# A hybrid sequence block with HGRN, S5 and attention branches

A Trainium2 kernel in Tile, and a series of changes to it. Each change is traced through the code, then its result is given.

The kernel normalises 512 rows of width 2048, transposes them into a channel-major pair `hT_hi` and `hT_lo`, and projects that pair into an S5 branch, an attention branch and an HGRN branch. Each projection product is three TensorE matmuls over high and low parts, accumulated in the PSUM pools `ps` and `sm`, while ScalarE and VectorE evacuate and combine the results. The branches are Python generators whose steps are interleaved by strings such as `"rfrfrf"`, so program order is set by how many times each one is advanced. Gates and projected tensors are parked in DRAM tiles by `keep` and brought back by `fetch`, then merged into `mer`, multiplied by `w_out` and normalised again. Semaphores come from tracked tile accesses, slots are shared by tag, and `tc.keep_in_program_order` pins a few instructions to the order in which they are written.

## The inputs

The reference program's inputs, by name, type and shape:

~~~text
x: float32 [1, 512, 2048]
norm_g: float32 [1, 2048]
w_in: float32 [1, 2048, 16392]
b_gate: float32 [1, 6144]
fox_bf: float32 [1, 8]
hg_lb: float32 [1, 1024]
hg_norm_g: float32 [1, 1024]
s5_a_re: float32 [1, 64, 64]
s5_a_im: float32 [1, 64, 64]
s5_log_dt: float32 [1, 64]
s5_b_re: float32 [1, 64, 64, 16]
s5_b_im: float32 [1, 64, 64, 16]
s5_c_re: float32 [1, 64, 16, 64]
s5_c_im: float32 [1, 64, 16, 64]
s5_d: float32 [1, 1024]
s5_w_glu: float32 [1, 1024, 2048]
w_br_a: float32 [1, 1024, 2048]
w_br_b: float32 [1, 1024, 2048]
w_br_c: float32 [1, 1024, 2048]
w_out: float32 [1, 2048, 2048]
final_g: float32 [2048]
~~~

## The kernel

This version passes the check below. Parts that the changes do not touch are left out, as marked.

~~~python
import math
from contextlib import ExitStack
import concourse.bass as bass
import concourse.tile as tile
from concourse import mybir
from concourse._compat import with_exitstack
F32 = mybir.dt.float32
F32R = mybir.dt.float32r
BF16 = mybir.dt.bfloat16
I32 = mybir.dt.int32
U8 = mybir.dt.uint8
AF = mybir.ActivationFunctionType
ALU = mybir.AluOpType
MULT, ADD, SUB, MAX, MIN = ALU.mult, ALU.add, ALU.subtract, ALU.max, ALU.min
P = 128
T = 512
NT = T // P
D = 2048
KD = D // P
W = 1024
KW = W // P
H = 8
EPS = 1e-6
CHUNK = 64
NCH = T // CHUNK
K2, T2 = KD // 2, T // 2
LEVELS = (1, 2, 4, 8, 16, 32, 64)
NPAIR = 32
QP = 4
NQ = NPAIR // QP
L = 4
NC = T // L
AHEAD = 200
NEG = -1.0e30
MAGIC = 12582912.0
# ... lines 36 to 41 left out
PI_CLAMP = 3.1415925
GELU_S = math.sqrt(2.0 / math.pi)
@with_exitstack
def hybrid_kernel(ctx: ExitStack, tc: tile.TileContext, a: dict, out: bass.AP, dbg=None):
    nc = tc.nc
    V, S, G, TE = nc.vector, nc.scalar, nc.gpsimd, nc.tensor
    tt, ts, stt = V.tensor_tensor, V.tensor_scalar, V.scalar_tensor_tensor
    const = ctx.enter_context(tc.tile_pool(name="const", bufs=1))
    wp = ctx.enter_context(tc.tile_pool(name="wp", bufs=2))
    ps = ctx.enter_context(tc.tile_pool(name="ps", bufs=4, space=bass.MemoryType.PSUM))
    sm = ctx.enter_context(tc.tile_pool(name="sm", bufs=4, space=bass.MemoryType.PSUM))
    def acc(name):
        return ps.tile([P, 512], F32, tag="acc", name=name)
    def small(name):
        return sm.tile([P, 512], F32, tag="small", name=name)
    def load_const(key, shape, dt=F32, pool=const):
        t = pool.tile(shape, dt, name=key + "_t")
        nc.gpsimd.dma_start(t, a[key])
        return t
    early = {}
    def split(src, hi, lo):
        S.copy(hi, src)
        tt(lo, src, hi.bitcast(F32), SUB)
    def stream(key, g, k0, nk, n, dst=None):
        if (key, g, k0) in early:
            return early.pop((key, g, k0))
        with tc.high_priority(offset=AHEAD):
            raw = wp.tile([P, nk, n], F32, tag="wraw", name="wraw", bufs=3)
            nc.sync.dma_start(raw, a[key][g][:, k0 * n:(k0 + nk) * n].rearrange("p (k n) -> p k n", k=nk))
            if dst is None:
                hi = wp.tile([P, nk, n], F32R, tag="whi", name="whi", bufs=2)
                lo = wp.tile([P, nk, n], F32R, tag="wlo", name="wlo", bufs=2)
# ... lines 74 to 76 left out
        return hi, lo
    def mm3(o, wh, wl, mh, ml, first, last, swap=False):
        if swap:
            wh, wl, mh, ml = mh, ml, wh, wl
        for i, (l_, r_) in enumerate(((wh, mh), (wh, ml), (wl, mh))):
            TE.matmul(o, l_, r_, start=first and i == 0, stop=last and i == 2)
    def proj_cm(key, g, nk_all, mh, ml, mk=acc, n=256, order=None):
        step = 1024 // n
        outs = [mk(f"{key}{g}_{c}") for c in range(n // P)]
        order = order or range(0, nk_all, step)
        for k0 in order:
            hi, lo = stream(key, g, k0, step, n)
            for c, o in enumerate(outs):
                cs = slice(c * P, (c + 1) * P)
                for k in range(step):
                    mm3(o, hi[:, k, cs], lo[:, k, cs], mh(k0 + k), ml(k0 + k),
                        k0 == order[0] and k == 0, k0 == order[-1] and k == step - 1)
        return outs
    def proj_tm(key, g, nk_all, sh, sl, n, mk=acc, step=4):
        outs = [mk(f"{key}{g}_{t}") for t in range(NT)]
        for k0 in range(0, nk_all, step):
            hi, lo = stream(key, g, k0, step, n)
            for t, o in enumerate(outs):
                for k in range(step):
                    mm3(o[:, :n], hi[:, k, :], lo[:, k, :], sh(k0 + k, t), sl(k0 + k, t),
                        k0 + k == 0, k0 + k == nk_all - 1, swap=True)
        return outs
    def rsqrt(pool, o, x, n):
        r = pool.tile([P, n], F32, tag="rsq_r", name="rsq_r")
        t = pool.tile([P, n], F32, tag="rsq_t", name="rsq_t")
        S.activation(r, x, AF.Ln)
        S.activation(r, r, AF.Exp, scale=-0.5)
        tt(t, r, r, MULT)
        tt(t, t, x, MULT)
        ts(t, t, -0.5, 1.5, MULT, ADD)
        tt(o, r, t, MULT)
    def cmul(o_r, o_i, a_r, a_i, b_r, b_i, t1, t2):
        tt(t1, a_r, b_r, MULT)
        tt(t2, a_i, b_i, MULT)
        tt(o_r, t1, t2, SUB)
        tt(t1, a_r, b_i, MULT)
        tt(t2, a_i, b_r, MULT)
        tt(o_i, t1, t2, ADD)
    def use_ln_exp():
        tc.keep_in_program_order(S.preload_act_table_set("natural_log_exp_and_others"))
    ident = const.tile([P, P], F32, name="ident")
    nc.scalar.dma_start(ident, a["c_ident"])
    ones = const.tile([P, P], F32, name="ones")
    V.memset(ones, 1.0)
    use_ln_exp()
    L_, R_ = "left", "right"
    def pool(name, side):
        cm = tc.tile_pool(name=name, bufs=1, side=side)
        return cm.__enter__(), lambda: cm.__exit__(None, None, None)
    par = const.tile([P, 3, NPAIR], F32, name="par")
    nc.scalar.dma_start(par, a["s5_par"])
    dcol = const.tile([32, NPAIR], F32, name="dcol")
    nc.scalar.dma_start(dcol, a["s5_dskip"])
    bg = const.tile([P, 3, KD], F32, name="bg")
    hp = ctx.enter_context(tc.tile_pool(name="hp", bufs=1))
    dp = ctx.enter_context(tc.tile_pool(name="dp", bufs=1, space=bass.MemoryType.DRAM))
    hT_hi = hp.tile([P, KD, T], F32R, tag="h0", name="hT_hi")
    hT_lo = hp.tile([P, KD, T], F32R, tag="h1", name="hT_lo")
    tf, end_tf = pool("tf", R_)
    T_hi = [tf.tile([P, K2, T2], F32R, name=f"T_hi{i}") for i in range(4)]
    T_lo = [tf.tile([P, K2, T2], F32R, name=f"T_lo{i}") for i in range(4)]
    xp, end_xp = pool("xp", R_)
    ng = const.tile([P, KD], F32, name="ng")
    xs = xp.tile([P, NT, D], F32, name="xs")
    with tc.high_priority():
        for t in range(NT):
            nc.sync.dma_start(xs[:, t], a["x"][t * P:(t + 1) * P, :])
    nc.scalar.dma_start(ng, a["norm_g"])
    sums = [xp.tile([P, 1], F32, name=f"ss{t}") for t in range(NT)]
    def square(t):
        tc.keep_in_program_order(
            S.activation(T_lo[t].rearrange("p k t -> p (k t)"), xs[:, t], AF.Square, accum_out=sums[t]))
    square(0)
    for t in range(NT):
        if t + 1 < NT:
            square(t + 1)
        ss = sums[t]
        rs = xp.tile([P, 1], F32, name="rs", bufs=NT)
        ts(ss, ss, 1.0 / D, EPS, MULT, ADD)
        rsqrt(xp, rs, ss, 1)
        for q in range(4):
            sl = slice(q * 512, (q + 1) * 512)
            last = ts(xs[:, t, sl], xs[:, t, sl], rs, None, MULT)
    tc.keep_in_program_order(last)
    for k in (0, K2):
        raw = wp.tile([P, 4, 256], F32, tag="wraw", name="wraw", bufs=3)
        tc.keep_in_program_order(nc.sync.dma_start(
            raw, a["w_sg"][0][:, k * 256:(k + 4) * 256].rearrange("p (k n) -> p k n", k=4)))
        hi = wp.tile([P, 4, 256], F32R, tag="whi", name="whi", bufs=2)
        lo = wp.tile([P, 4, 256], F32R, tag="wlo", name="wlo", bufs=2)
        tc.keep_in_program_order(S.copy(hi, raw))
        tc.keep_in_program_order(tt(lo, raw, hi.bitcast(F32), SUB))
        early["w_sg", 0, k] = hi, lo
    def b_half(k, l):
        return xs[:, 2 * l:2 * l + 2, k * P:(k + 1) * P]
    for k in [k0 + d for k0 in (0, 4) for d in (*range(4), *range(K2, K2 + 4))]:
        pt = small("pt")
        for t in range(NT):
            TE.transpose(pt[:, t * P:(t + 1) * P], xs[:, t, k * P:(k + 1) * P], ident)
        hi = S.activation(hT_hi[:, k], pt, AF.Copy, scale=ng[:, k:k + 1])
        lo = stt(hT_lo[:, k], pt, ng[:, k:k + 1], hT_hi[:, k].bitcast(F32), MULT, SUB)
        if k == 0:
            tc.keep_in_program_order(hi)
            tc.keep_in_program_order(lo)
        S.activation(xs[:, :, k * P:(k + 1) * P], pt.rearrange("p (t n) -> p t n", t=NT), AF.Copy,
                     scale=ng[:, k:k + 1])
    def h_sums():
        tp = lambda v: v.rearrange("p (l n) -> p l n", l=2)
        for k in range(K2):
            b11, b12, b21, b22 = (b_half(k + K2 * j, l) for j in range(2) for l in range(2))
            t1, t2, t3, t4 = ts_ = [xp.tile([P, T2], F32, name=f"t{i}") for i in range(4)]
            for o, x, y in ((t1, b12, b11), (t3, b22, b12), (t2, b22, tp(t1)), (t4, tp(t2), b21)):
                tt(tp(o), x, y, SUB)
            for i, t_ in enumerate(ts_):
                S.copy(T_hi[i][:, k], t_)
                tt(T_lo[i][:, k], t_, T_hi[i][:, k].bitcast(F32), SUB)
    def hh(k):
        return hT_hi[:, k, :]
    def hl(k):
        return hT_lo[:, k, :]
    def hth(k, t):
        return hT_hi[:, k, t * P:(t + 1) * P]
    def htl(k, t):
        return hT_lo[:, k, t * P:(t + 1) * P]
    kept = {}
    def keep(key, g, t_):
        d = kept[key, g] = dp.tile([P, 2, T], F32, name=f"keep_{key}{g}")
        nc.scalar.dma_start(d.rearrange("p i t -> p (i t)"), t_)
    def fetch(pl, key, g, i=None, tag="kept", bufs=2):
        with tc.high_priority(offset=AHEAD):
            t_ = pl.tile([P, 2, T] if i is None else [P, T], F32, tag=tag, name=tag, bufs=bufs)
            nc.gpsimd.dma_start(t_, kept[key, g] if i is None else kept[key, g][:, i])
        return t_
    def silu2(key, g, z, o):
        for c in range(2):
            th = gw.tile([P, T], F32, name="th")
            S.activation(th, z[c], AF.Tanh, scale=0.5)
            stt(o[:, c], th, 1.0, z[c], ADD, MULT)
        keep(key, g, o.rearrange("p c t -> p (c t)"))
    def gate(n, g, z):
        for c in range(2):
            d = 2 * g + c
            S.activation(z[:, c], z[:, c], AF.Tanh, scale=0.5, bias=bg[:, "abc".index(n), d:d + 1])
        keep("mg" + n, g, z.rearrange("p c t -> p (c t)"))
    gw, end_gw = pool("gw", L_)
    for g in range(3):
        z = gw.tile([P, 2, T], F32, tag="z", name="z", bufs=2)
        silu2("sg", g, proj_cm("w_sg", g, KD, hh, hl, order=(0, 8, 4, 12)), z)
        if g == 0:
            h_sums()
    end_xp()
    nc.scalar.dma_start(bg, a["b_gate"])
    tc.keep_in_program_order(ts(bg, bg, 0.5, None, MULT))
    sw, end_sw = pool("sw", R_)
    count = {"form": 0, "prod": 0}
    def strassen(key, g, n=256, slots=False):
        def bh(j, l):
            ks, tl_ = slice(j * K2, (j + 1) * K2), slice(l * T2, (l + 1) * T2)
            return hT_hi[:, ks, tl_], hT_lo[:, ks, tl_]
        a_ = {}
        gt = G.tensor_tensor
        def raw(i, j):
            if j not in a_:
                a_[j] = t_ = sw.tile([P, K2 * 256], F32, name="raw", bufs=3)
                if n == 256:
                    nc.sync.dma_start(t_, a[key][g][:, j * K2 * 256:(j + 1) * K2 * 256])
                    t_ = t_.rearrange("p (k i n) -> p i k n", i=2, n=P)
                else:
                    t_ = t_.rearrange("p (i k n) -> p i k n", i=2, n=P)
                    for b in range(2):
                        nc.sync.dma_start(t_[:, b], a[key][2 * g + b][:, j * K2 * P:(j + 1) * K2 * P]
                                          .rearrange("p (k n) -> p k n", n=P))
                a_[j] = t_
            return a_[j][:, i]
        def sum_(n, x, y, op, o=None):
            a_[n] = wp.tile([P, K2, P], F32, tag="wraw", name=n, bufs=3) if o is None else o
            gt(a_[n], x, y, op)
        def form(n):
            if n == "s2":
                sum_("s1", raw(1, 0), raw(1, 1), ADD)
                sum_("s2", a_["s1"], raw(0, 0), SUB)
            elif n == "s3":
                sum_("s3", raw(0, 0), raw(1, 0), SUB)
            elif n == "s4":
                sum_("s4", raw(0, 1), a_["s2"], SUB, a_["s2"])
# ... lines 267 to 270 left out
            hi = pl.tile([P, K2, P], F32R, tag="whi", name="whi", bufs=nb)
            lo = pl.tile([P, K2, P], F32R, tag="wlo", name="wlo", bufs=nb)
            split(src, hi, lo)
            return hi, lo
        def prod(n, b):
            with tc.high_priority(offset=AHEAD):
                hi, lo = form(n)
            count["prod"] += 1
            o = (acc if count["prod"] % 2 else small)("r")[:, :T2]
            for k in range(K2):
                mm3(o, hi[:, k], lo[:, k], b[0][:, k], b[1][:, k], k == 0, k == K2 - 1)
            return o
        def tf_(i):
            return T_hi[i], T_lo[i]
        def half(nm):
            return sw.tile([P, T2], F32, tag=nm, name=nm)
        p1, u2, u3 = half("p1"), half("u2"), half("u3")
        o = gw.tile([P, 2, T], F32, tag="z", name="z", bufs=2)
        def end(i, l, x, y, op):
            if slots:
                d = o[:, i].rearrange("p (t c) -> p c t", t=L)[:, l * (NC // 2):(l + 1) * (NC // 2)]
                x, y = (v.rearrange("p (c t) -> p c t", t=L) for v in (x, y))
            else:
                d = o[:, i, l * T2:(l + 1) * T2]
            tt(d, x, y, op)
# ... lines 296 to 321 left out
    def s5_gen(sp, y_s):
        N = NPAIR
        def tl(nm, shape=None, **kw):
            return sp.tile(shape or [P, N], F32, name=nm, **kw)
        Z = [tl(f"Z{i}", [P, QP, L, 2, 16]) for i in range(2)]
        CA = [tl(f"CA{i}", [P, QP, L + 1, 2, 16]) for i in range(2)]
        TZ = tl("TZ", [P, QP, L, 32])
        EX = [tl(f"EX{i}", [P, QP, NC + 1]) for i in range(2)]
# ... lines 330 to 333 left out
        k_ = sp.tile([P, N], I32, name="k_")
# ... lines 335 to 390 left out
        NU = 7
        u_r, u_i = tl("u_r", [P, NU, N]), tl("u_i", [P, NU, N])
        w_r, w_i, v_r, v_i = tl("w_r"), tl("w_i"), tl("v_r"), tl("v_i")
        def unit(o_r, o_i, x_r, x_i):
            tt(t1, x_r, x_r, MULT)
            tt(t2, x_i, x_i, MULT)
            tt(t1, t1, t2, ADD)
            ts(t1, t1, -0.5, 1.5, MULT, ADD)
            tt(o_r, x_r, t1, MULT)
            tt(o_i, x_i, t1, MULT)
# ... lines 401 to 408 left out
        def su(q):
            U = tl("U", [P, QP, NC], bufs=2)
            z = kept["su", q // 2][:, q % 2].rearrange("(j r) (t c) -> t r j c", j=QP, t=L)
            for t in range(L):
                nc.gpsimd.dma_start(U[32 * (L - 1 - t):32 * (L - t)], z[t])
            return U
        def out_(q, ga):
            pt = small("s5yt")
            for t in range(L):
                TE.transpose(pt[:, t * P:(t + 1) * P], ga[:, t * P:(t + 1) * P], ident)
            S.activation(y_s[:, q].rearrange("p (c t) -> p t c", t=L),
                         pt.rearrange("p (t c) -> p t c", t=L), AF.Copy, scale=0.5)
        TA, TB = tl("TA", [P, QP, NC]), tl("TB", [P, QP, NC])
        def tables(q):
# ... lines 423 to 451 left out
            PH = [tl(f"PH{i}", [P, QP, NC]) for i in range(2)]
# ... lines 453 to 466 left out
        def matrices(q):
            js = slice(q * QP, (q + 1) * QP)
            VIN = [tl(f"VIN{i}", [P, QP, P]) for i in range(2)]
# ... lines 470 to 490 left out
        for q in range(NQ + 1):
# ... lines 492 to 498 left out
            VIN = matrices(q)
# ... lines 500 to 506 left out
            WV = [tl(f"WV{i}", [P, QP, NC]) for i in range(2)]
# ... lines 508 to 533 left out
    def fox_gen(fp, c_s):
        tri = load_const("c_tri", [P, P], pool=fp)
        cmask = load_const("c_cmask", [P, P], pool=fp)
        cmask_bf = fp.tile([P, P], BF16, name="cmask_bf")
        ident_bf = fp.tile([P, P], BF16, name="ident_bf")
        V.tensor_copy(cmask_bf, cmask)
        V.tensor_copy(ident_bf, ident)
        bf = fp.tile([P, H], F32, name="bf")
        nc.gpsimd.dma_start(bf, a["fox_bf"].partition_broadcast(P))
        scale = float(P) ** -0.5
        def values(p):
            v_ps = proj_tm("w_fv", p, KD, hth, htl, 258)
            v_s = fp.tile([P, NT, 256], F32, name="v_s", bufs=2)
            fx = fp.tile([P, NT, 2], F32, name="fx")
# ... lines 548 to 550 left out
            ls, z, z2, pl = (fp.tile([P, NT, 2], F32, name=n, bufs=2) for n in ("ls", "lz", "lz2", "lp"))
# ... lines 552 to 563 left out
            lsp = fp.tile([P, NT, 2], F32, name="lsp", bufs=2)
# ... lines 565 to 569 left out
        def queries(h):
            q_ps, = proj_cm("w_fq", h, KD, hh, hl, n=P)
            q_s = fp.tile([P, T], F32, name="q_s", bufs=2)
            S.activation(q_s, q_ps, AF.Copy, scale=scale)
            return q_s
        def keys(h):
            k_ps, = proj_cm("w_fk", h, KD, hh, hl, n=P)
            k_s = fp.tile([P, T], F32, name="k_s", bufs=2)
            S.copy(k_s, k_ps)
            return k_s
# ... lines 580 to 585 left out
        for h in range(H):
# ... lines 587 to 589 left out
            if i == 0:
# ... lines 591 to 594 left out
                ct = fp.tile([P, NT, 2], F32, name="ct")
                V.tensor_copy(ct, pc[:, 0:8].rearrange("p (t h) -> p t h", h=2))
            dg = fp.tile([P, NT, P], F32, name="dg")
# ... lines 598 to 600 left out
            pr = [fp.tile([P, (t + 1) * P], F32, name=f"pr{t}") for t in range(NT)]
            mx = fp.tile([P, NT], F32, name="mx")
            sums = fp.tile([P, NT], F32, name="sums")
# ... lines 604 to 606 left out
            for t in range(NT):
# ... lines 608 to 611 left out
                V.tensor_tensor_reduce(pr[t], sc[:, :n], pr[t], 1.0, -3.0e38, ADD, MAX,
                                       accum_out=mx[:, t:t + 1])
                ts(mx[:, t:t + 1], mx[:, t:t + 1], -1.0, None, MULT)
                S.activation(pr[t], pr[t], AF.Exp, bias=mx[:, t:t + 1], accum_out=sums[:, t:t + 1])
                V.reciprocal(sums[:, t:t + 1], sums[:, t:t + 1])
                ts(pr[t], pr[t], sums[:, t:t + 1], None, MULT)
            yield
            if h + 1 < H:
                if i == 0:
                    hgrn_values(h // 2)
                else:
                    nv = values(h // 2 + 1)
                yield
                nq = queries(h + 1)
                yield
            PT = [fp.tile([P, T - j * P], F32, name=f"PT{j}") for j in range(NT)]
            for j in range(NT):
                pt = small("pt2")
                for t in range(j, NT):
                    TE.transpose(pt[:, t * P:(t + 1) * P], pr[t][:, j * P:(j + 1) * P], ident)
                S.copy(PT[j], pt[:, j * P:])
            yield
            if h + 1 < H:
                nk = keys(h + 1)
                yield
            po = small("po")
            for j in range(NT):
                TE.matmul(po[:, j * P:], v_s[:, j, i * P:(i + 1) * P], PT[j], start=j == 0, stop=j == NT - 1)
            stt(c_s[:, h], po, 0.5, gs, MULT, MULT)
            yield
    def hgrn_gen(gp, a_s):
        reset = load_const("c_reset", [P, T], pool=gp)
        half = lambda t_: (t_[..., 0:CHUNK], t_[..., CHUNK:P])
        id64 = gp.tile([P, CHUNK], F32, name="id64")
        tt(id64, *half(ident), ADD)
        lm = gp.tile([P, len(LEVELS) - 1, CHUNK], U8, name="lm")
        for n0 in (0, 4):
            n = min(4, len(LEVELS) - 1 - n0)
            lmf = gp.tile([P, T], F32, tag="X", name="lmf", bufs=3)
            nc.gpsimd.dma_start(lmf[:, :n * P], a["c_levels"][:, n0 * P:(n0 + n) * P])
            tt(lm[:, n0:n0 + n], *half(lmf[:, :n * P].rearrange("p (n s) -> p n s", s=P)), ADD)
        STs = [gp.tile([P, NT, P], F32, name=f"STf{i}") for i in range(2)]
        for st in STs:
            G.memset(st[CHUNK:, :, 0:CHUNK], 0.0)
        lb_in = load_const("hg_lb", [P, H], pool=gp)
        hng = load_const("hg_norm_g", [P, H], pool=gp)
        lb, tmp, a_lb, l1m, dlm = (gp.tile([P, H], F32, name=n) for n in ("lb", "lbt", "a_lb", "l1m", "dlm"))
        use_ln_exp()
        tt(tmp, lb_in, lb_in, SUB)
        S.activation(tmp, tmp, AF.Exp)
        V.reciprocal(lb, tmp)
        tt(tmp, tmp, lb, MULT)
        tt(lb, tmp, tmp, SUB)
        ts(a_lb, lb, 2.0 ** -64, None, MAX)
        S.activation(a_lb, a_lb, AF.Ln)
        ts(tmp, lb, 0.0, NEG, ALU.is_le, MULT)
        tt(a_lb, a_lb, tmp, ADD)
        S.activation(l1m, lb, AF.Ln, scale=-1.0, bias=1.0)
        tt(dlm, l1m, a_lb, SUB)
        def t5(nm, **kw):
            return gp.tile([P, T], F32, tag=nm, name=nm, **kw)
        def decays(h):
            hc = slice(h, h + 1)
            z = fetch(gp, "hf", h // 2, h % 2, tag="z")
            e, ls, k = t5("e"), t5("ls"), t5("k", bufs=2)
            S.activation(e, z, AF.Abs)
            S.activation(e, e, AF.Exp, scale=-1.0)
            S.activation(e, e, AF.Ln, bias=1.0)
            stt(ls, z, 0.0, e, MIN, SUB)
            tt(k, ls, z, SUB)
            S.activation(k, k, AF.Exp, bias=l1m[:, hc])
            S.activation(e, ls, AF.Abs, bias=dlm[:, hc])
            S.activation(e, e, AF.Exp, scale=-1.0)
            S.activation(e, e, AF.Ln, bias=1.0)
            ts(ls, ls, l1m[:, hc], a_lb[:, hc], ADD, MAX)
            tt(ls, ls, e, ADD)
            F = t5("F", bufs=2)
            V.tensor_tensor_scan(F, reset, ls, 0.0, MULT, ADD)
            return k, F
        ts(hng, hng, 0.5, None, MULT)
        def queries(h):
            return fetch(gp, "hq", h // 2, h % 2, tag="q")
        def gates(h):
            return fetch(gp, "hg", h // 2, h % 2, tag="gs")
        nxt = decays(0), queries(0), gates(0)
        for h in range(H):
            i = h % 2
            hc = slice(h, h + 1)
            (k, F), q, gs = nxt
            v_s = v_s if i else fetch(gp, "hi", h // 2, tag="hv_s").rearrange("p i t -> p (i t)").rearrange("p (t n) -> p t n", t=NT)
            more = h + 1 < H
            if more:
                kF = decays(h + 1)
            SC = gp.tile([P, NT, CHUNK], F32, name="SC")
            def chunks(nm, x, y):
                o = small(nm)[:, 0:NT * CHUNK]
                for t in range(NT):
                    for c in range(2):
                        sl = slice((2 * t + c) * CHUNK, (2 * t + c + 1) * CHUNK)
                        TE.matmul(o[c * CHUNK:(c + 1) * CHUNK, t * CHUNK:(t + 1) * CHUNK], x[:, sl], y[:, sl],
                                  start=True, stop=True)
                return o.rearrange("p (t s) -> p t s", t=NT)
            tt(SC, chunks("hpd", k, q), id64.unsqueeze(1).to_broadcast([P, NT, CHUNK]), MULT)
            def level(n, X):
                V.copy_predicated(SC, lm[:, n, :].unsqueeze(1).to_broadcast([P, NT, CHUNK]), chunks("hpl", X, X))
            for n, b in enumerate(LEVELS[:-1]):
                nb = T // (2 * b)
                X, E = t5("X", bufs=3), t5("E", bufs=2)
                v = lambda t_: t_.rearrange("p (n h b) -> p n h b", h=2, b=b)
                Fv, Xv, Ev = v(F), v(X), v(E)
                mid = Fv[:, :, 0, b - 1:b].to_broadcast([P, nb, b])
                tt(Ev[:, :, 0], mid, Fv[:, :, 0], SUB)
                tt(Ev[:, :, 1], Fv[:, :, 1], mid, SUB)
                S.activation(E, E, AF.Exp)
                tt(Xv[:, :, 0], Ev[:, :, 0], v(k)[:, :, 0], MULT)
                tt(Xv[:, :, 1], Ev[:, :, 1], v(q)[:, :, 1], MULT)
                level(n, X)
                if n == 2:
                    if more:
                        q_ = queries(h + 1)
                    yield
            if more:
                g_ = gates(h + 1)
            yield
            c3 = lambda t_: t_.rearrange("p (c s) -> p c s", s=CHUNK)
            F3 = c3(F)
            eL = gp.tile([P, NCH, 1], F32, name="eL")
            S.activation(eL, F3[:, :, CHUNK - 1:], AF.Exp)
            Kd, Qd = t5("X", bufs=3), t5("X", bufs=3)
            tt(c3(Kd), F3[:, :, CHUNK - 1:].to_broadcast([P, NCH, CHUNK]), F3, SUB)
            S.activation(Kd, Kd, AF.Exp)
            S.activation(Qd, F, AF.Exp)
            tt(Kd, Kd, k, MULT)
            tt(Qd, Qd, q, MULT)
            p6 = small("hpl")[:, 0:NT * CHUNK]
            for t in range(NT):
                TE.matmul(p6[0:CHUNK, t * CHUNK:(t + 1) * CHUNK], c3(Kd)[:, 2 * t], c3(Qd)[:, 2 * t + 1],
                          start=True, stop=True)
            ST = STs[i]
            S.copy(ST[0:CHUNK, :, CHUNK:P], p6[0:CHUNK].rearrange("p (t s) -> p t s", t=NT))
            S.copy(ST[0:CHUNK, :, 0:CHUNK], SC[0:CHUNK])
            S.copy(ST[CHUNK:, :, CHUNK:P], SC[CHUNK:])
            K3, Q3 = c3(Kd), c3(Qd)
            for c, o in ((0, 1), (4, 5)):
                ts(K3[:, c], K3[:, c], eL[:, o], None, MULT)
            for c, o in ((3, 2), (7, 6)):
                ts(Q3[:, c], Q3[:, c], eL[:, o], None, MULT)
            po = small("hpo")
            for j in (0, 2):
                TE.matmul(po[:, j * P:(j + 1) * P], Kd[:, j * P:(j + 1) * P],
                          Qd[:, (j + 1) * P:(j + 2) * P], start=True, stop=True)
            S1 = gp.tile([P, 2, P], F32, name="S1")
            S.copy(S1, po.rearrange("p (n h s) -> p n h s", h=2, s=P)[:, :, 0])
            ee = gp.tile([P, 2, 1], F32, name="ee")
            tt(ee[:, 0], eL[:, 2], eL[:, 3], MULT)
            tt(ee[:, 1], eL[:, 4], eL[:, 5], MULT)
            KQ = t5("X", bufs=3)
            K2, Q2 = KQ[:, 0:256], KQ[:, 256:512]
            ts(K2[:, 0:P], Kd[:, 0:P], ee[:, 0], None, MULT)
            ts(K2[:, P:P + 64], Kd[:, P:P + 64], eL[:, 3], None, MULT)
            V.tensor_copy(K2[:, P + 64:], Kd[:, P + 64:256])
            V.tensor_copy(Q2[:, 0:64], Qd[:, 256:320])
            ts(Q2[:, 64:P], Qd[:, 320:384], eL[:, 4], None, MULT)
            ts(Q2[:, P:], Qd[:, 384:512], ee[:, 1], None, MULT)
            p2 = small("hp2")
            for j in range(2):
                TE.matmul(p2[:, j * 256:(j + 1) * 256], K2[:, j * P:(j + 1) * P], Q2, start=True, stop=True)
            S2 = gp.tile([P, 2, 2, P], F32, name="S2")
            S.copy(S2, p2.rearrange("p (j i s) -> p j i s", j=2, i=2))
            def blk(s_, t):
                if t == s_:
                    return ST[:, t]
                if t == s_ + 1 and s_ != 1:
                    return S1[:, s_ // 2]
                return S2[:, s_, t - 2]
            pout = small("hpout")
            for t in range(NT):
                for s_ in range(t + 1):
                    TE.matmul(pout[:, t * P:(t + 1) * P], blk(s_, t), v_s[:, s_, i * P:(i + 1) * P],
                              start=s_ == 0, stop=s_ == t)
            if more:
                nxt = kF, q_, g_
            sq, o_s = t5("E", bufs=2), t5("E", bufs=2)
            ss = gp.tile([P, NT], F32, name="oss")
            rs = gp.tile([P, NT], F32, name="ors")
            for t in range(NT):
                sl = slice(t * P, (t + 1) * P)
                S.activation(sq[:, sl], pout[:, sl], AF.Square, accum_out=ss[:, t:t + 1])
            ts(ss, ss, 1.0 / P, EPS, MULT, ADD)
            rsqrt(gp, rs, ss, NT)
            tt(o_s.rearrange("p (t s) -> p t s", t=NT), pout.rearrange("p (t s) -> p t s", t=NT),
               rs.unsqueeze(2).to_broadcast([P, NT, P]), MULT)
            yield
            pt = small("hpt")
            for t in range(NT):
                sl = slice(t * P, (t + 1) * P)
                TE.transpose(pt[:, sl], o_s[:, sl], ident)
            stt(a_s[:, h], pt, hng[:, hc], gs, MULT, MULT)
    cy, end_cy = pool("cy", L_)
    c_s = cy.tile([P, KW, T], F32, tag="s0", name="c_s")
    y_s = cy.tile([P, KW, T], F32, tag="s1", name="y_s")
    def hgrn_values(p):
        v_ps = proj_tm("w_hi", p, KD, hth, htl, 256)
        v_s = wp.tile([P, NT, 256], F32, tag="wraw", name="hv", bufs=3)
        for t in range(NT):
            S.copy(v_s[:, t], v_ps[t][:, 0:256])
        keep("hi", p, v_s.rearrange("p t n -> p (t n)"))
    fp, end_fp = pool("fox", R_)
    sp, end_sp = pool("s5", L_)
    s5, fox = s5_gen(sp, y_s), fox_gen(fp, c_s)
    for o in "fssfssfs" + "fsffsffsfs" * (H - 1):
        next(s5 if o == "s" else fox, None)
    for _ in s5:
        pass
    end_sp()
    def split_branch(o, src, ks=range(KW)):
        for k in ks:
            split(src[:, k], o[0][:, k], o[1][:, k])
        return lambda k: o[0][:, k], lambda k: o[1][:, k]
    def pair(tag, nm):
        t_ = hp.tile([P, 2, KW, T], F32R, tag=tag, name=nm)
        return t_[:, 0], t_[:, 1]
    def merge(pl, mer, key, bh, bl, first=False):
        for g in range(KD // 2):
            th = fetch(pl, "mg" + key, g)
            b_ps = proj_cm("w_br" + key, g, KW, bh, bl)
            for c in range(2):
                d = 2 * g + c
                stt(mer[:, d] if first else th[:, c], th[:, c], 1.0, b_ps[c], ADD, MULT)
                if not first:
                    tt(mer[:, d], th[:, c], mer[:, d], ADD)
            yield
    later = {}
    def glu_and_merges(pl):
        use_ln_exp()
        yh, yl = split_branch(pair("h1", "y_hl"), y_s)
        b_s = cy.tile([P, KW, T], F32, tag="s1", name="b_s")
        for g in range(KW // 2):
            p2 = fetch(pl, "sg", g)
            z1 = proj_cm("w_glu1", g, KW, yh, yl)
            yield
            z2 = proj_cm("w_glu2", g, KW, yh, yl)
            for c in range(2):
                th = pl.tile([P, T], F32, tag="th", name="th", bufs=2)
                S.activation(th, z2[c], AF.Abs)
                S.activation(th, th, AF.Exp, scale=-1.0)
                S.activation(th, th, AF.Ln, bias=1.0)
                stt(th, z2[c], 0.0, th, MIN, SUB)
                S.activation(th, th, AF.Exp)
                tt(th, th, z1[c], MULT)
                stt(b_s[:, 2 * g + c], th, 0.5, p2[:, c], MULT, MULT)
            yield
        branch = pair("h0", "cb_hl")
        ch, cl = split_branch(branch, c_s)
        later["mer"] = mer = hp.tile([P, KD, T], F32, tag="h1", name="mer")
        yield from merge(pl, mer, "c", ch, cl, first=True)
        bh, bl = split_branch(branch, b_s)
        later["a"] = [cy.tile([P, KW, T], F32R, tag=f"s{i}", name=f"a_hl{i}") for i in range(2)]
        yield from merge(pl, mer, "b", bh, bl)
    kp, end_kp = pool("kp", L_)
    rest = glu_and_merges(kp)
    for o in "rfrfrf":
        next(fox if o == "f" else rest)
    end_fp()
    gp, end_gp = pool("hg", R_)
    a_s = gp.tile([P, KW, T], F32, name="a_s")
    hgrn = hgrn_gen(gp, a_s)
    done = 0
    for h in range(H):
        for o in "grgrgr" if h % 2 else "grgrg":
            next(hgrn if o == "g" else rest, None)
        if "a" in later:
            split_branch(later["a"], a_s, range(done, h))
            done = h
    next(rest, None)
    next(hgrn, None)
    ah, al = split_branch(later["a"], a_s, range(done, H))
    end_gp()
    for _ in rest:
        pass
    mer = later["mer"]
    for _ in merge(kp, mer, "a", ah, al):
        pass
    end_kp()
    end_cy()
    lp, end_lp = pool("lp", R_)
    m_lo = lp.tile([P, KD, T], F32R, name="m_lo")
    m_hi = hp.tile([P, KD, T], F32R, tag="h0", name="m_hi")
    for k in range(KD):
        split(mer[:, k], m_hi[:, k], m_lo[:, k])
    op, end_op = pool("op", R_)
    fg = op.tile([P, D], F32, name="fg")
    nc.gpsimd.dma_start(fg, a["final_g"].partition_broadcast(P))
    xo = [op.tile([P, D], F32, name=f"xo{t}") for t in range(NT)]
    for t in range(NT):
        nc.gpsimd.dma_start(xo[t], a["x"][t * P:(t + 1) * P, :])
    use_ln_exp()
    mh = lambda k, t: m_hi[:, k, t * P:(t + 1) * P]
    ml = lambda k, t: m_lo[:, k, t * P:(t + 1) * P]
    NG = D // 512
    ss = [op.tile([P, NG], F32, name=f"ss{t}") for t in range(NT)]
    def finish(t, g, o_ps):
        sl = slice(g * 512, (g + 1) * 512)
        sq = op.tile([P, 512], F32, name="sq", bufs=2)
        stt(xo[t][:, sl], o_ps, 0.5, xo[t][:, sl], MULT, ADD)
        S.activation(sq, xo[t][:, sl], AF.Square, accum_out=ss[t][:, g:g + 1])
        tt(xo[t][:, sl], xo[t][:, sl], fg[:, sl], MULT)
    for g in range(NG - 1):
        o_ps = proj_tm("w_out", g, KD, mh, ml, 512, step=2, mk=acc if g % 2 else small)
        for t in range(NT):
            finish(t, g, o_ps[t])
    wl, end_wl = pool("wl", L_)
    wl_hi = hp.tile([P, KD, 512], F32R, tag="h1", name="wl_hi")
    wl_lo = wl.tile([P, KD, 512], F32R, name="wl_lo")
    for k in range(0, KD, 2):
        stream("w_out", NG - 1, k, 2, 512, dst=(wl_hi[:, k:k + 2], wl_lo[:, k:k + 2]))
    for t in range(NT):
# ... lines 929 to 932 left out
        s1 = op.tile([P, 1], F32, name="s1", bufs=2)
        rs = op.tile([P, 1], F32, name="rs", bufs=2)
# ... lines 935 to 948 left out
_COLS = {}
# ... lines 950 to 955 left out
def _layout(inp):
    import numpy as np
    def f(n):
        return np.asarray(inp[n])
    def blocks(w, n):
        k, m = w.shape
        return np.ascontiguousarray(w.reshape(k // P, P, m // n, n).transpose(2, 1, 0, 3).reshape(m // n, P, -1))
    w_in = f("w_in")[0]
    def cols(n):
        o, w = _COLS[n]
        return w_in[:, o:o + w]
# ... lines 967 to 986 left out
    r["w_out"] = blocks(f("w_out")[0], 512)
    def gp(v):
        return v.reshape(NPAIR, 2, 64).transpose(1, 2, 0).reshape(P, NPAIR)
    ld = np.broadcast_to(f("s5_log_dt")[0][:, None], (64, 64))
# ... lines 991 to 1004 left out
def kernel(**inputs):
# ... lines 1006 to 1010 left out
    args = {k[3:]: nc.dram_tensor(k, v.shape, mybir.dt.from_np(v.dtype), kind="ExternalInput").ap()
            for k, v in arrays.items()}
    out = nc.dram_tensor("out_0", (T, D), F32, kind="ExternalOutput").ap()
# ... lines 1014 to 1018 left out
~~~

## The check

Each version is built for the chip and then run in the instruction-level simulator with its race detector on. The run must end, and the outputs must be finite and agree with the reference within bounds. A version can fail by a data race (a PSUM bank conflict among them), a semaphore race, a deadlock, NaN or inf, wrong values, a read of memory that it has not written, or a refusal by the build. The simulator fills memory that was never written with NaN and refuses most reads of bytes that still belong to an earlier tile. Tile gives a tile its slot at its first write; tiles of one tag take their slots in the order in which the code first writes them, while other ready work may be reordered; a deadlock over slots is found when the kernel is built.

## Change 1, to the kernel above

~~~diff
--- before.py
+++ after.py
@@ -147,16 +147,11 @@
         for t in range(NT):
             nc.sync.dma_start(xs[:, t], a["x"][t * P:(t + 1) * P, :])
     nc.scalar.dma_start(ng, a["norm_g"])
-    sums = [xp.tile([P, 1], F32, name=f"ss{t}") for t in range(NT)]
-    def square(t):
-        tc.keep_in_program_order(
-            S.activation(T_lo[t].rearrange("p k t -> p (k t)"), xs[:, t], AF.Square, accum_out=sums[t]))
-    square(0)
     for t in range(NT):
-        if t + 1 < NT:
-            square(t + 1)
-        ss = sums[t]
+        sq = T_lo[t].rearrange("p k t -> p (k t)")
+        ss = xp.tile([P, 1], F32, name="ss", bufs=NT)
         rs = xp.tile([P, 1], F32, name="rs", bufs=NT)
+        S.activation(sq, xs[:, t], AF.Square, accum_out=ss)
         ts(ss, ss, 1.0 / D, EPS, MULT, ADD)
         rsqrt(xp, rs, ss, 1)
         for q in range(4):
@@ -230,8 +225,7 @@
         if g == 0:
             h_sums()
     end_xp()
-    nc.scalar.dma_start(bg, a["b_gate"])
-    tc.keep_in_program_order(ts(bg, bg, 0.5, None, MULT))
+    ts(bg, bg, 0.5, None, MULT)
     sw, end_sw = pool("sw", R_)
     count = {"form": 0, "prod": 0}
     def strassen(key, g, n=256, slots=False):
~~~

The change computes each row tile's `AF.Square` sum inside the normalisation loop rather than one tile ahead, and drops the `b_gate` transfer and the pinning at the halving of `bg`. Two things are to be checked: whether the scratch in `T_lo[t]` is finished with before `h_sums` writes there, and whether `bg` holds the gate biases when `ts(bg, bg, 0.5, None, MULT)` reads it.

Each `S.activation(sq, xs[:, t], AF.Square, accum_out=ss)` fills `T_lo[t]` with 8 · 256 = 2048 elements, and the sum that matters goes to `ss`. From `ss` comes `rs`, and `rs` scales `xs[:, t]`. Each `pt` is transposed from all four `xs[:, t]`, and a copy of `pt` is written back into `xs`. `h_sums` reads those columns through `b_half` and only then writes `T_lo[i][:, k]`. Its writes therefore stand behind all four squares by data, and the scratch is finished with.

`bg` is `const.tile([P, 3, KD], F32, name="bg")`, 3 · 16 = 48 words per partition, and allocation puts nothing in them. The diff deletes `nc.scalar.dma_start(bg, a["b_gate"])`, which filled the tile after `end_xp()`. What remains there is `ts(bg, bg, 0.5, None, MULT)`, whose source and destination are the same tile.

VectorE must read `bg` to compute what it writes, so this multiply reads 48 words per partition with no write in front of it to wait for. On a chip the gates would take arbitrary biases.

Verdict: it reads memory that it has not written, or goes out of bounds.

Result: the version read memory that it had not written, or went out of bounds.

~~~text
RuntimeError: Attempt to read data for sbuf tensor bg_76 (id: 10) accessed memory that's uninitialized
~~~

## Change 2, to the kernel above

This one passes the check and is taken as given; a later change starts from it.

~~~diff
--- before.py
+++ after.py
@@ -147,16 +147,11 @@
         for t in range(NT):
             nc.sync.dma_start(xs[:, t], a["x"][t * P:(t + 1) * P, :])
     nc.scalar.dma_start(ng, a["norm_g"])
-    sums = [xp.tile([P, 1], F32, name=f"ss{t}") for t in range(NT)]
-    def square(t):
-        tc.keep_in_program_order(
-            S.activation(T_lo[t].rearrange("p k t -> p (k t)"), xs[:, t], AF.Square, accum_out=sums[t]))
-    square(0)
     for t in range(NT):
-        if t + 1 < NT:
-            square(t + 1)
-        ss = sums[t]
+        sq = T_lo[t].rearrange("p k t -> p (k t)")
+        ss = xp.tile([P, 1], F32, name="ss", bufs=NT)
         rs = xp.tile([P, 1], F32, name="rs", bufs=NT)
+        S.activation(sq, xs[:, t], AF.Square, accum_out=ss)
         ts(ss, ss, 1.0 / D, EPS, MULT, ADD)
         rsqrt(xp, rs, ss, 1)
         for q in range(4):
@@ -195,6 +190,7 @@
             for i, t_ in enumerate(ts_):
                 S.copy(T_hi[i][:, k], t_)
                 tt(T_lo[i][:, k], t_, T_hi[i][:, k].bitcast(F32), SUB)
+    nc.scalar.dma_start(bg, a["b_gate"])
     def hh(k):
         return hT_hi[:, k, :]
     def hl(k):
@@ -230,8 +226,7 @@
         if g == 0:
             h_sums()
     end_xp()
-    nc.scalar.dma_start(bg, a["b_gate"])
-    tc.keep_in_program_order(ts(bg, bg, 0.5, None, MULT))
+    ts(bg, bg, 0.5, None, MULT)
     sw, end_sw = pool("sw", R_)
     count = {"form": 0, "prod": 0}
     def strassen(key, g, n=256, slots=False):
@@ -641,18 +636,12 @@
             yield
     def hgrn_gen(gp, a_s):
         reset = load_const("c_reset", [P, T], pool=gp)
-        half = lambda t_: (t_[..., 0:CHUNK], t_[..., CHUNK:P])
-        id64 = gp.tile([P, CHUNK], F32, name="id64")
-        tt(id64, *half(ident), ADD)
-        lm = gp.tile([P, len(LEVELS) - 1, CHUNK], U8, name="lm")
+        lm = gp.tile([P, len(LEVELS), P], U8, name="lm")
         for n0 in (0, 4):
-            n = min(4, len(LEVELS) - 1 - n0)
+            n = min(4, len(LEVELS) - n0)
             lmf = gp.tile([P, T], F32, tag="X", name="lmf", bufs=3)
             nc.gpsimd.dma_start(lmf[:, :n * P], a["c_levels"][:, n0 * P:(n0 + n) * P])
-            tt(lm[:, n0:n0 + n], *half(lmf[:, :n * P].rearrange("p (n s) -> p n s", s=P)), ADD)
-        STs = [gp.tile([P, NT, P], F32, name=f"STf{i}") for i in range(2)]
-        for st in STs:
-            G.memset(st[CHUNK:, :, 0:CHUNK], 0.0)
+            V.tensor_copy(lm[:, n0:n0 + n], lmf[:, :n * P].rearrange("p (n s) -> p n s", s=P))
         lb_in = load_const("hg_lb", [P, H], pool=gp)
         hng = load_const("hg_norm_g", [P, H], pool=gp)
         lb, tmp, a_lb, l1m, dlm = (gp.tile([P, H], F32, name=n) for n in ("lb", "lbt", "a_lb", "l1m", "dlm"))
@@ -702,18 +691,20 @@
             more = h + 1 < H
             if more:
                 kF = decays(h + 1)
-            SC = gp.tile([P, NT, CHUNK], F32, name="SC")
-            def chunks(nm, x, y):
-                o = small(nm)[:, 0:NT * CHUNK]
+            ST = gp.tile([P, NT, P], F32, name="ST", bufs=2)
+            pd = small("hpd")
+            for t in range(NT):
+                sl = slice(t * P, (t + 1) * P)
+                TE.matmul(pd[:, sl], k[:, sl], q[:, sl], start=True, stop=True)
+            tt(ST, pd.rearrange("p (t s) -> p t s", t=NT),
+               ident.unsqueeze(1).to_broadcast([P, NT, P]), MULT)
+            def level(n, X):
+                pl = small("hpl")
                 for t in range(NT):
-                    for c in range(2):
-                        sl = slice((2 * t + c) * CHUNK, (2 * t + c + 1) * CHUNK)
-                        TE.matmul(o[c * CHUNK:(c + 1) * CHUNK, t * CHUNK:(t + 1) * CHUNK], x[:, sl], y[:, sl],
-                                  start=True, stop=True)
-                return o.rearrange("p (t s) -> p t s", t=NT)
-            tt(SC, chunks("hpd", k, q), id64.unsqueeze(1).to_broadcast([P, NT, CHUNK]), MULT)
-            def level(n, X):
-                V.copy_predicated(SC, lm[:, n, :].unsqueeze(1).to_broadcast([P, NT, CHUNK]), chunks("hpl", X, X))
+                    sl = slice(t * P, (t + 1) * P)
+                    TE.matmul(pl[:, sl], X[:, sl], X[:, sl], start=True, stop=True)
+                V.copy_predicated(ST, lm[:, n, :].unsqueeze(1).to_broadcast([P, NT, P]),
+                                  pl.rearrange("p (t s) -> p t s", t=NT))
             for n, b in enumerate(LEVELS[:-1]):
                 nb = T // (2 * b)
                 X, E = t5("X", bufs=3), t5("E", bufs=2)
@@ -737,20 +728,16 @@
             F3 = c3(F)
             eL = gp.tile([P, NCH, 1], F32, name="eL")
             S.activation(eL, F3[:, :, CHUNK - 1:], AF.Exp)
-            Kd, Qd = t5("X", bufs=3), t5("X", bufs=3)
+            Kd, Qd, X = t5("X", bufs=3), t5("X", bufs=3), t5("E", bufs=2)
             tt(c3(Kd), F3[:, :, CHUNK - 1:].to_broadcast([P, NCH, CHUNK]), F3, SUB)
             S.activation(Kd, Kd, AF.Exp)
             S.activation(Qd, F, AF.Exp)
             tt(Kd, Kd, k, MULT)
             tt(Qd, Qd, q, MULT)
-            p6 = small("hpl")[:, 0:NT * CHUNK]
-            for t in range(NT):
-                TE.matmul(p6[0:CHUNK, t * CHUNK:(t + 1) * CHUNK], c3(Kd)[:, 2 * t], c3(Qd)[:, 2 * t + 1],
-                          start=True, stop=True)
-            ST = STs[i]
-            S.copy(ST[0:CHUNK, :, CHUNK:P], p6[0:CHUNK].rearrange("p (t s) -> p t s", t=NT))
-            S.copy(ST[0:CHUNK, :, 0:CHUNK], SC[0:CHUNK])
-            S.copy(ST[CHUNK:, :, CHUNK:P], SC[CHUNK:])
+            v = lambda t_: t_.rearrange("p (n h s) -> p n h s", h=2, s=CHUNK)
+            V.tensor_copy(v(X)[:, :, 0], v(Kd)[:, :, 0])
+            V.tensor_copy(v(X)[:, :, 1], v(Qd)[:, :, 1])
+            level(len(LEVELS) - 1, X)
             K3, Q3 = c3(Kd), c3(Qd)
             for c, o in ((0, 1), (4, 5)):
                 ts(K3[:, c], K3[:, c], eL[:, o], None, MULT)
@@ -843,7 +830,6 @@
             yield
     later = {}
     def glu_and_merges(pl):
-        use_ln_exp()
         yh, yl = split_branch(pair("h1", "y_hl"), y_s)
         b_s = cy.tile([P, KW, T], F32, tag="s1", name="b_s")
         for g in range(KW // 2):
@@ -853,13 +839,9 @@
             z2 = proj_cm("w_glu2", g, KW, yh, yl)
             for c in range(2):
                 th = pl.tile([P, T], F32, tag="th", name="th", bufs=2)
-                S.activation(th, z2[c], AF.Abs)
-                S.activation(th, th, AF.Exp, scale=-1.0)
-                S.activation(th, th, AF.Ln, bias=1.0)
-                stt(th, z2[c], 0.0, th, MIN, SUB)
-                S.activation(th, th, AF.Exp)
-                tt(th, th, z1[c], MULT)
-                stt(b_s[:, 2 * g + c], th, 0.5, p2[:, c], MULT, MULT)
+                S.activation(th, z2[c], AF.Tanh, scale=0.5)
+                stt(th, th, 1.0, z1[c], ADD, MULT)
+                stt(b_s[:, 2 * g + c], th, 0.25, p2[:, c], MULT, MULT)
             yield
         branch = pair("h0", "cb_hl")
         ch, cl = split_branch(branch, c_s)
~~~

## Change 3, on top of change 2

This one passes the check and is taken as given; a later change starts from it.

~~~diff
--- before.py
+++ after.py
@@ -186,7 +186,7 @@
             b11, b12, b21, b22 = (b_half(k + K2 * j, l) for j in range(2) for l in range(2))
             t1, t2, t3, t4 = ts_ = [xp.tile([P, T2], F32, name=f"t{i}") for i in range(4)]
             for o, x, y in ((t1, b12, b11), (t3, b22, b12), (t2, b22, tp(t1)), (t4, tp(t2), b21)):
-                tt(tp(o), x, y, SUB)
+                G.tensor_tensor(tp(o), x, y, SUB)
             for i, t_ in enumerate(ts_):
                 S.copy(T_hi[i][:, k], t_)
                 tt(T_lo[i][:, k], t_, T_hi[i][:, k].bitcast(F32), SUB)
@@ -803,22 +803,21 @@
         for t in range(NT):
             S.copy(v_s[:, t], v_ps[t][:, 0:256])
         keep("hi", p, v_s.rearrange("p t n -> p (t n)"))
-    fp, end_fp = pool("fox", R_)
-    sp, end_sp = pool("s5", L_)
+    fp, end_fp = pool("fox", L_)
+    sp, end_sp = pool("s5", R_)
     s5, fox = s5_gen(sp, y_s), fox_gen(fp, c_s)
     for o in "fssfssfs" + "fsffsffsfs" * (H - 1):
         next(s5 if o == "s" else fox, None)
     for _ in s5:
         pass
     end_sp()
-    def split_branch(o, src, ks=range(KW)):
-        for k in ks:
-            split(src[:, k], o[0][:, k], o[1][:, k])
-        return lambda k: o[0][:, k], lambda k: o[1][:, k]
-    def pair(tag, nm):
-        t_ = hp.tile([P, 2, KW, T], F32R, tag=tag, name=nm)
-        return t_[:, 0], t_[:, 1]
-    def merge(pl, mer, key, bh, bl, first=False):
+    def split_branch(o, src):
+        for k in range(KW):
+            split(src[:, k], o[:, 0, k], o[:, 1, k])
+        return lambda k: o[:, 0, k], lambda k: o[:, 1, k]
+    def branch():
+        return hp.tile([P, 2, KW, T], F32R, tag="h0", name="branch")
+    def merge(pl, key, bh, bl, first=False):
         for g in range(KD // 2):
             th = fetch(pl, "mg" + key, g)
             b_ps = proj_cm("w_br" + key, g, KW, bh, bl)
@@ -828,9 +827,8 @@
                 if not first:
                     tt(mer[:, d], th[:, c], mer[:, d], ADD)
             yield
-    later = {}
     def glu_and_merges(pl):
-        yh, yl = split_branch(pair("h1", "y_hl"), y_s)
+        yh, yl = split_branch(branch(), y_s)
         b_s = cy.tile([P, KW, T], F32, tag="s1", name="b_s")
         for g in range(KW // 2):
             p2 = fetch(pl, "sg", g)
@@ -843,41 +841,34 @@
                 stt(th, th, 1.0, z1[c], ADD, MULT)
                 stt(b_s[:, 2 * g + c], th, 0.25, p2[:, c], MULT, MULT)
             yield
-        branch = pair("h0", "cb_hl")
-        ch, cl = split_branch(branch, c_s)
-        later["mer"] = mer = hp.tile([P, KD, T], F32, tag="h1", name="mer")
-        yield from merge(pl, mer, "c", ch, cl, first=True)
-        bh, bl = split_branch(branch, b_s)
-        later["a"] = [cy.tile([P, KW, T], F32R, tag=f"s{i}", name=f"a_hl{i}") for i in range(2)]
-        yield from merge(pl, mer, "b", bh, bl)
-    kp, end_kp = pool("kp", L_)
+        yield from merge(pl, "c", *split_branch(branch(), c_s), first=True)
+        yield from merge(pl, "b", *split_branch(branch(), b_s))
+    mer = hp.tile([P, KD, T], F32, tag="h1", name="mer")
+    ap, end_ap = pool("ap", R_)
+    a_s = ap.tile([P, KW, T], F32, name="a_s")
+    kp, end_kp = pool("kp", R_)
     rest = glu_and_merges(kp)
     for o in "rfrfrf":
         next(fox if o == "f" else rest)
     end_fp()
     gp, end_gp = pool("hg", R_)
-    a_s = gp.tile([P, KW, T], F32, name="a_s")
     hgrn = hgrn_gen(gp, a_s)
-    done = 0
-    for h in range(H):
-        for o in "grgrgr" if h % 2 else "grgrg":
-            next(hgrn if o == "g" else rest, None)
-        if "a" in later:
-            split_branch(later["a"], a_s, range(done, h))
-            done = h
-    next(rest, None)
-    next(hgrn, None)
-    ah, al = split_branch(later["a"], a_s, range(done, H))
+    for o in "grgrgr" * H:
+        next(hgrn if o == "g" else rest, None)
+    for _ in hgrn:
+        pass
     end_gp()
     for _ in rest:
         pass
-    mer = later["mer"]
-    for _ in merge(kp, mer, "a", ah, al):
-        pass
     end_kp()
     end_cy()
-    lp, end_lp = pool("lp", R_)
+    lp, end_lp = pool("lp", L_)
     m_lo = lp.tile([P, KD, T], F32R, name="m_lo")
+    br, end_br = pool("br", R_)
+    for _ in merge(br, "a", *split_branch(br.tile([P, 2, KW, T], F32R, name="branch_a"), a_s)):
+        pass
+    end_br()
+    end_ap()
     m_hi = hp.tile([P, KD, T], F32R, tag="h0", name="m_hi")
     for k in range(KD):
         split(mer[:, k], m_hi[:, k], m_lo[:, k])
~~~

## Change 4, to the kernel above

~~~diff
--- before.py
+++ after.py
@@ -147,16 +147,11 @@
         for t in range(NT):
             nc.sync.dma_start(xs[:, t], a["x"][t * P:(t + 1) * P, :])
     nc.scalar.dma_start(ng, a["norm_g"])
-    sums = [xp.tile([P, 1], F32, name=f"ss{t}") for t in range(NT)]
-    def square(t):
-        tc.keep_in_program_order(
-            S.activation(T_lo[t].rearrange("p k t -> p (k t)"), xs[:, t], AF.Square, accum_out=sums[t]))
-    square(0)
     for t in range(NT):
-        if t + 1 < NT:
-            square(t + 1)
-        ss = sums[t]
+        sq = T_lo[t].rearrange("p k t -> p (k t)")
+        ss = xp.tile([P, 1], F32, name="ss", bufs=NT)
         rs = xp.tile([P, 1], F32, name="rs", bufs=NT)
+        S.activation(sq, xs[:, t], AF.Square, accum_out=ss)
         ts(ss, ss, 1.0 / D, EPS, MULT, ADD)
         rsqrt(xp, rs, ss, 1)
         for q in range(4):
~~~

The change computes each row tile's `AF.Square` sum inside the normalisation loop, without pinning it to program order, into an `ss` tile with `bufs=NT`. Two things are to be checked: whether each `ss` keeps its own slot until `rsqrt` has used it, and whether the remaining `tc.keep_in_program_order` chain, from `last` on, can be scheduled with the squares left free.

The loop makes four `ss` tiles with `bufs=NT`, which is four slots, so none is reused. In each round the square writes `ss` through `accum_out`, `ts(ss, ss, 1.0 / D, EPS, MULT, ADD)` rewrites it, and `rsqrt` reads it in `S.activation(r, x, AF.Ln)` and `tt(t, t, x, MULT)`. `rsq_r` and `rsq_t` have one slot each; the next round's first write waits for `tt(o, r, t, MULT)`, which needs only its own round. Each sum stays in place until it is used.

`last` scales `xs[:, 3, 1536:2048]` and needs `rs` of the fourth round, hence its square and the transfer of `xs[:, 3]`. None of those waits on a pinned instruction that is written later. The pinned weight rounds take two of three `wraw` slots and two of two `whi` and `wlo`, so they wait for no matmul.

The pinned `hi` and `lo` for `k == 0` need `pt`, whose four transposes need scaled rows from all four free squares, all written earlier. The halving of `bg` follows its own transfer. Each of these waits points backwards in program order, so the chain can be scheduled.

Verdict: it passes the check.

Result: the version passed the check.

## Change 5, on top of change 3

~~~diff
--- before.py
+++ after.py
@@ -855,8 +855,6 @@
     hgrn = hgrn_gen(gp, a_s)
     for o in "grgrgr" * H:
         next(hgrn if o == "g" else rest, None)
-    for _ in hgrn:
-        pass
     end_gp()
     for _ in rest:
         pass
~~~

The change removes the loop that runs `hgrn` to exhaustion after the interleaved `"grgrgr" * H` steps and before `end_gp()`. Two things are to be checked: whether those steps alone carry `hgrn_gen` through its write of `a_s[:, h]` for every head, and whether all instructions that use tiles of `gp` are issued before `end_gp()`.

`hgrn_gen` yields three times per head: under `if n == 2:`, after the level loop, and just before `pt = small("hpt")`. Eight heads give 24 yields, and `"grgrgr" * H` holds 3 · 8 = 24 `g` steps. The write `stt(a_s[:, h], pt, hng[:, hc], gs, MULT, MULT)` stands after the third yield, so step 4 issues it for head 0, and step 3`h` + 4 for head `h`. Head 7 needs step 25. The 24th step stops at its third yield, so `a_s[:, 0]` to `a_s[:, 6]` are written and `a_s[:, 7]` is not.

The suspended generator issues nothing further. Everything it did issue on tiles of `gp` came before `end_gp()`, so that place holds.

`a_s` lies in `ap`, opened on the right side after `end_sp()` released that side. With no write, the bytes of slice 7 still belong to a tile of the S5 pool. `split_branch` runs `k` from 0 to 7, and its `split` begins with `S.copy(hi, src)`. At `k` = 7 that copy reads the earlier tile's bytes; on a chip, head 7 would be garbage.

Verdict: it reads memory that it has not written, or goes out of bounds.

Result: the version read memory that it had not written, or went out of bounds.

~~~text
RuntimeError: Attempt to read data for sbuf tensor a_s_16317 (id: 1688) accessed memory that's potentially conflicting with
  - ga_16300 (line 320, id: 1686)
~~~

## Change 6, to the kernel above

~~~diff
--- before.py
+++ after.py
@@ -843,7 +843,6 @@
             yield
     later = {}
     def glu_and_merges(pl):
-        use_ln_exp()
         yh, yl = split_branch(pair("h1", "y_hl"), y_s)
         b_s = cy.tile([P, KW, T], F32, tag="s1", name="b_s")
         for g in range(KW // 2):
@@ -853,13 +852,9 @@
             z2 = proj_cm("w_glu2", g, KW, yh, yl)
             for c in range(2):
                 th = pl.tile([P, T], F32, tag="th", name="th", bufs=2)
-                S.activation(th, z2[c], AF.Abs)
-                S.activation(th, th, AF.Exp, scale=-1.0)
-                S.activation(th, th, AF.Ln, bias=1.0)
-                stt(th, z2[c], 0.0, th, MIN, SUB)
-                S.activation(th, th, AF.Exp)
-                tt(th, th, z1[c], MULT)
-                stt(b_s[:, 2 * g + c], th, 0.5, p2[:, c], MULT, MULT)
+                S.activation(th, z2[c], AF.Tanh, scale=0.5)
+                stt(th, th, 1.0, z1[c], ADD, MULT)
+                stt(b_s[:, 2 * g + c], th, 0.25, p2[:, c], MULT, MULT)
             yield
         branch = pair("h0", "cb_hl")
         ch, cl = split_branch(branch, c_s)
~~~

The change computes the GLU sigmoid from one `AF.Tanh` in place of the `Abs`, `Exp` and `Ln` sequence, and drops `use_ln_exp()` from `glu_and_merges`. Two things are to be checked: whether the factor 0.25 on `(th + 1) * z1` gives the same `b_s` as before, and whether each later `Exp` and `Ln` activation runs with a table set that holds it.

The replaced lines build min(`z2`, 0) − ln(1 + exp(−|`z2`|)), the log of the sigmoid, take its `Exp`, multiply by `z1[c]`, then by 0.5 and `p2[:, c]`. The new ones put tanh(`z2`/2) in `th`, and `stt(th, th, 1.0, z1[c], ADD, MULT)` makes (1 + tanh(`z2`/2)) · `z1`. Since 1 + tanh(`z2`/2) is twice the sigmoid, the factor 0.25 leaves 0.5 · sigmoid · `z1` · `p2`, the same `b_s`. Each `stt` takes at most one operand from PSUM, `z1[c]`, and the in-place update of `th` is elementwise.

`rest` reaches a `Tanh` at every second of its first eight `r` steps. The first falls among the last `fox` steps and the other three between `hgrn` steps, which use `Exp` and `Ln`, so the active table set can change there. The Trainium skill, "ScalarE: Activation LUTs", states that a pass of the compiler back end puts a load before every activation that needs one. Correctness does not hang on the deleted preload. `hgrn_gen` and the final normalisation also keep their own `use_ln_exp()`. Each later `Exp` and `Ln` finds its table.

Verdict: it passes the check.

Result: the version passed the check.
